# A change to a kernel

A Trainium2 kernel in raw Bass. Each change is traced through the code before it is run; then its result is given, and at the end why.

## The inputs

From the reference program:

~~~python
D_MODEL = 1024
BATCH = 1
SEQ = 256
DEPTH = 1
DEC_BATCH = 1
DEC_SEQ = 512
PAST_LEN = 128
N_META = 16
EPS = 1e-6
D_FF = 2816
SSD_D_INNER = D_MODEL
SSD_HEADDIM = 64
SSD_HEADS = SSD_D_INNER // SSD_HEADDIM
SSD_GROUPS = 4
SSD_STATE = 128
SSD_CONV = 5
SSD_CHUNK = 128
SSD_GN = SSD_GROUPS * SSD_STATE
SSD_CONV_DIM = SSD_D_INNER + 2 * SSD_GN
HG_WIDTH = D_MODEL
HG_HEADDIM = 128
HG_HEADS = HG_WIDTH // HG_HEADDIM
HG_CHUNK = 64
IN_WIDTHS = (SSD_D_INNER, SSD_CONV_DIM, 2 * SSD_HEADS, HG_WIDTH, 2 * HG_WIDTH, HG_WIDTH, HG_WIDTH, 2 * D_MODEL)
IN_COLS = sum(IN_WIDTHS)
kernel_name = 'hybrid_ssd_hgrn2_bidir_encoder'
_drawn_inputs = setup_inputs
def setup_inputs(seed: int = 0) -> dict:
    key = jax.random.key(seed)
    ks = jax.random.split(key, 26)
    nrm = lambda k, shape, scale: jax.random.normal(k, shape, jnp.float32) * scale
    gain = lambda k, shape: 1.0 + 0.05 * jax.random.normal(k, shape, jnp.float32)
    dt0 = jnp.exp(jax.random.uniform(ks[0], (DEPTH, 2, SSD_HEADS), jnp.float32, np.log(1e-3), np.log(1e-1)))
    return {
        'x_prompt': nrm(ks[1], (BATCH, SEQ, D_MODEL), 1.0),
        'x_sample': nrm(ks[2], (DEC_BATCH, DEC_SEQ, D_MODEL), 1.0),
        'meta_tokens': nrm(ks[3], (N_META, D_MODEL), 1.0),
        'ffn1_norm': gain(ks[4], (DEPTH, D_MODEL)),
        'ffn1_w_gate_up': nrm(ks[5], (DEPTH, D_MODEL, 2 * D_FF), D_MODEL ** -0.5),
        'ffn1_w_down': nrm(ks[6], (DEPTH, D_FF, D_MODEL), D_FF ** -0.5),
        'mix_norm': gain(ks[7], (DEPTH, D_MODEL)),
        'w_in': nrm(ks[8], (DEPTH, D_MODEL, IN_COLS), D_MODEL ** -0.5),
        'ssd_conv_w': nrm(ks[9], (DEPTH, SSD_CONV, SSD_CONV_DIM), SSD_CONV ** -0.5),
        'ssd_conv_b': nrm(ks[10], (DEPTH, SSD_CONV_DIM), 0.02),
        'ssd_dt_bias': dt0 + jnp.log(-jnp.expm1(-dt0)),
        'ssd_a_log': jnp.log(jax.random.uniform(ks[11], (DEPTH, 2, SSD_HEADS), jnp.float32, 1.0, 16.0)),
        'ssd_d': gain(ks[12], (DEPTH, SSD_HEADS)),
        'ssd_norm': gain(ks[13], (DEPTH, SSD_D_INNER)),
        'ssd_w_proj': nrm(ks[14], (DEPTH, SSD_D_INNER, D_MODEL), SSD_D_INNER ** -0.5),
        'hg_lb_table': nrm(ks[15], (2, DEPTH + 1, HG_WIDTH), 0.1),
        'hg_norm': gain(ks[16], (DEPTH, HG_WIDTH)),
        'hg_w_proj': nrm(ks[17], (DEPTH, HG_WIDTH, D_MODEL), HG_WIDTH ** -0.5),
        'w_out': nrm(ks[18], (DEPTH, D_MODEL, D_MODEL), D_MODEL ** -0.5),
        'ffn2_norm': gain(ks[19], (DEPTH, D_MODEL)),
        'ffn2_w_gate_up': nrm(ks[20], (DEPTH, D_MODEL, 2 * D_FF), D_MODEL ** -0.5),
        'ffn2_w_down': nrm(ks[21], (DEPTH, D_FF, D_MODEL), D_FF ** -0.5),
        'final_norm': gain(ks[22], (D_MODEL,)),
    }
def setup_inputs(seed=0):
    import zlib
    import numpy as np
    out = dict(_drawn_inputs(seed))
    spreads = {}
    factors = {'ssd_conv_b': 3.891,
     'ssd_d': 5.606,
     'hg_lb_table': 8.0,
     'hg_norm': 4.17,
     'ffn2_norm': 3.323}
    for name, (base, spread) in spreads.items():
        noise = np.random.default_rng([zlib.crc32(name.encode()), seed]).standard_normal(out[name].shape)
        drawn = base * np.exp(spread * noise) if base else spread * noise
        out[name] = __import__('jax').numpy.asarray(drawn.astype(out[name].dtype))
    for name, factor in factors.items():
        out[name] = (out[name] * factor).astype(out[name].dtype)
    return out
~~~

## The kernel

This version passes the check below. Parts that the changes do not touch are left out, as marked.

~~~python
from contextlib import ExitStack
import concourse.bass as bass
from concourse import mybir
P = 128
F32 = mybir.dt.float32
F32R = mybir.dt.float32r
I32 = mybir.dt.int32
ALU = mybir.AluOpType
ACT = mybir.ActivationFunctionType
D = 1024
KT = D // P
D_FF = 2816
N_META, N_P, N_S = 16, 256, 512
NT = N_META + N_P + N_S
NX = N_P + N_S
# ... lines 16 to 19 left out
BANK = 512
PC = 2 * BANK - NT
SPLIT = NT - BANK
# ... lines 23 to 25 left out
PLAIN = 2
PAIRS = 4
GROUPS_W = (D_FF // P - PLAIN) // PAIRS
# ... lines 29 to 34 left out
HK = KT // 2
# ... lines 36 to 38 left out
NC = NX // P
CP = N_P // P
# ... lines 41 to 57 left out
def unit(nf, p, m, last=False):
    return ALL_UNITS * nf + 1 + len(WINO) * p + KT * (p // PAIRS) + WINO.index(m) - (last and p == PAIRS - 1 and m in ("M3", "M4"))
def down_unit(nf, d, last=False):
# ... lines 61 to 63 left out
        self.eng, self.sem, self.n, self.stride, self.i, self.start = eng, sem, 0, 0, None, 0
# ... lines 65 to 67 left out
    def wait(self, back=0):
# ... lines 69 to 75 left out
def build(nc, x_prompt, x_sample, meta_tokens, ffn1_norm, ffn1_w_gate_up, ffn1_w_down, mix_norm, w_in,
# ... lines 77 to 79 left out
    with ctx:
        def sb(name, shape, dt=F32, where=ctx):
            return where.enter_context(nc.sbuf_tensor(name, shape, dt))
        def sem(name):
            return ctx.enter_context(nc.semaphore(name))
        xh = sb("xh", [P, KT, NT], F32R)
        xl = sb("xl", [P, KT, NT], F32R)
        raw = [sb(f"raw{s}", [P, KT, P]) for s in range(2)]
        whi = [sb(f"whi{s}", [P, KT, P], F32R) for s in range(2)]
        wlo = [sb(f"wlo{s}", [P, KT, P], F32R) for s in range(2)]
        vec_a = sb("vec_a", [P, P])
        vec_b = sb("vec_b", [P, 6 * KT])
        ident = sb("ident", [P, P])
        ones = sb("ones", [P, P])
        strict = [sb(f"strict{d}", [P, P], F32R) for d in range(2)]
        incl = [sb(f"incl{d}", [P, P]) for d in range(2)]
        incl64 = [sb(f"incl64{d}", [P, P]) for d in range(2)]
        eps = sb("eps", [P, 1])
        lb = sb("lb", [P, 2, KT])
        oml = sb("oml", [P, 2, KT])
        lbs = sb("lbs", [P, 4, 2, KT])
        dtb = sb("dtb", [P, 2, HEADS])
        alog = sb("alog", [P, 2, HEADS])
        aneg = sb("aneg", [P, 2, HEADS])
        dt_t = sb("dt_t", [P, NC + 1, 2, HEADS])
        da_t = sb("da_t", [P, NC + 1, 2, HEADS])
        da_hi = sb("da_hi", [P, NC, 2, HEADS], F32R)
        da_lo = sb("da_lo", [P, NC, 2, HEADS], F32R)
        w_t = sb("w_t", [P, NC + 1, 2, HEADS])
        cd_t = sb("cd_t", [P, NC, 2, HEADS])
# ... lines 110 to 115 stand in the diff
        acc = work[:, 4 * NT:5 * NT]
        rx = [work[:, D * n:D * (n + 1)].rearrange("p (t m) -> p t m", m=P) for n in range(2)]
        sx = [work[:, 2 * D + HK * P * n:2 * D + HK * P * (n + 1)].rearrange("p (t m) -> p t m", m=P) for n in range(2)]
        r1, r2 = [work[:, 3 * D + NT // 2 * n:3 * D + NT // 2 * (n + 1)] for n in range(2)]
# ... lines 120 to 123 left out
        norm_w = {n: vec_b[:, KT * k:KT * (k + 1)] for k, n in enumerate(["ffn1", "mix", "ssd", "hg", "ffn2", "final"])}
        def scope(make):
            with ExitStack() as s:
                return make(lambda name, shape, dt=F32: sb(name, shape, dt, s))
        def ffn_mem(new, t, H):
            tokens = lambda n: new(f"{n}{t}", [P, 4, HK, H], F32R)
# ... lines 130 to 137 left out
        f2 = scope(lambda new: ffn_mem(new, 2, NX // 2))
        f1["ts"] = scope(lambda new: [new("pad_t", [P, (KT + 2 + 2 * PAIRS) * NT + 4 * HK * NT // 2]), new("ts1", [P, 4, HK, NT // 2])])[1]
        f2["ts"] = scope(lambda new: [new("pad_u", [P, KT, NT]), new("ts2", [P, 4, HK, NX // 2])])[1]
        f3 = scope(lambda new: dict(_pad=new("pad_y", [P, KT + 2, NT]), y=[new(f"y{c}", [P, D]) for c in range(NC)]))
        f0 = scope(lambda new: dict(_pad=new("pad_x", [P, KT + 2, NT]), x=[new(f"x{n}", [P, D]) for n in range(7)],
                                    xs=new("xs", [P, D]), va=new("va", [P, P]), vf=new("vf", [KT, P]), vb=new("vb", [5 * KT, P]),
# ... lines 144 to 179 left out
        gate, prod = zs, ys
        back = [v[:, 0:NX] for v in (rs, acc)]
        hg, hq = zs, ys
        dif, osq = rs, acc[:, 0:NX]
        slot = [ctx.enter_context(nc.psum_tensor(f"slot{s}", [P, 2 * BANK], F32)) for s in range(2)]
        aux2 = [ctx.enter_context(nc.psum_tensor(f"aux{s}", [P, 2 * BANK], F32)) for s in range(2)]
        out_ps = slot + aux2
        turn_ps = [slot[0], slot[1], slot[0], aux2[0], aux2[1], aux2[0], aux2[1]]
        aux = [aux2[b // 2][:, BANK * (b % 2):BANK * (b % 2 + 1)] for b in range(4)]
        h_spill = nc.dram_tensor("h_spill", (P, KT, NX), F32, kind="Internal").ap()
        m_spill = nc.dram_tensor("m_spill", (KT, P, NX), F32, kind="Internal").ap()
        vec_in = sem("vec_in")
        vf_in, vf_mm, vf_ok = sem("vf_in"), sem("vf_mm"), sem("vf_ok")
        const_ok = sem("const_ok")
# ... lines 194 to 204 left out
        sq_ok, acc_ok = sem("sq_ok"), sem("acc_ok")
        norm_mm, rs_ln, rs_ok = sem("norm_mm"), sem("rs_ln"), sem("rs_ok")
        tmp_ok, xh_ok = sem("tmp_ok"), sem("xh_ok")
# ... lines 208 to 210 left out
        gu_in = [[sem(f"g_in{b}"), sem(f"u_in{b}")] for b in range(2)]
        dn_in = [sem(f"dn_in{h}") for h in range(4)]
        sx_ok, q_hi, q_lo, q_mm = sem("sx_ok"), sem("q_hi"), sem("q_lo"), sem("q_mm")
        r1_ok, r2_ok, r3_ok, u_ok = sem("r1_ok"), sem("r2_ok"), sem("r3_ok"), sem("u_ok")
# ... lines 215 to 221 stand in the diff
        dt_mm, dt_abs, dt_exp, dt_ok, dt_sum, dt_dec, dt_all = (
            sem(n) for n in ("dt_mm", "dt_abs", "dt_exp", "dt_ok", "dt_sum", "dt_dec", "dt_all"))
        z_ok, conv_ok, co_ok, tr_mm, tr_ok = (sem(n) for n in ("z_ok", "conv_ok", "co_ok", "tr_mm", "tr_ok"))
        gat_ok, xw_ok, up_mm, up_ok = sem("gat_ok"), sem("xw_ok"), sem("up_mm"), sem("up_ok")
# ... lines 226 to 236 left out
        out_mm, out_ok, out_done = sem("out_mm"), [sem("out_ok0"), sem("out_ok1")], sem("out_done")
# ... lines 238 to 248 left out
        H_END = [sum(map(len, H_BANKS[:u + 1])) for u in range(len(H_BANKS))]
        X_TILES = [(meta_tokens, 0, N_META, 0)] + [(x_prompt[0], P * c, P, N_META + P * c) for c in range(CP)] + \
            [(x_sample[0], P * c, P, N_META + N_P + P * c) for c in range(NC - CP)]
# ... lines 252 to 259 stand in the diff
            r = RING[v % 4] ^ (2 * (J_FF2 % 2) if v >= ALL_UNITS else 0)
            return w[r // 2][:, HK * (r % 2):HK * (r % 2 + 1), :]
        def operand(m, b):
            g, u = raw_gu[b]
            return {"M1": g[:, 0:HK, :], "M2": g[:, HK:KT, :], "M4": u[:, HK:KT, :], "M5": sx[0], "M6": sx[1], "M7": sx[0],
                    "M3": sx[1]}[m]
        def down_raw(d):
            return raw[d % 4 // 2][:, HK * (d % 2):HK * (d % 2 + 1), :]
        def opens(G):
            return G[1] is None and G[0] == 0
        def over_groups(eng, body):
            body((0, None), False)
            with eng.Fori(1, GROUPS_W - 1) as g:
                body((0, g), False)
            body((GROUPS_W - 1, None), True)
# ... lines 275 to 281 left out
        def _(sp):
# ... lines 283 to 288 left out
            for n, (src, r, k, _) in enumerate(X_TILES):
# ... lines 290 to 297 left out
            def ffn(j0, _m, _c0, w_gu, w_down):
                nf = 1 if j0 else 0
                up = w_gu[:, D_FF:]
                def pair_in(p, G):
                    for q, w in enumerate((w_gu, up)):
# ... lines 303 to 307 left out
                sp.wait_ge(tf_ok, 4 * HK * (nf + 1))
# ... lines 309 to 359 left out
            for n, c in enumerate(OUT_ORDER):
                dst = y_prompt[0] if c < CP else y_sample[0]
                r = P * c if c < CP else P * (c - CP)
                sp.wait_ge(out_ok[n in OUT_DVE], out_count(n))
                sp.dma_start(dst[r:r + P, :], f3["y"][c][:, :]).then_inc(out_done, 16)
            sp.wait_ge(out_done, 16 * NC)
        @block.tensor
        def _(pe):
# ... lines 368 to 389 left out
            def norm_sum(n, c0):
                pe.wait_ge(acc_ok, ACC[n] + 9)
                for u, v in halves(c0):
                    mm = pe.matmul(aux2[0][:, PC + u:PC + v], ones[:, :], acc[:, u:v], start=True, stop=True)
                mm.then_inc(norm_mm, 1)
            def half_sum(r, u, e, count, done):
                pe.wait_ge(acc_ok, ACC[r] + count)
                pe.matmul(aux2[0][:, PC + u:PC + e], ones[:, :], acc[:, u:e], start=True, stop=True).then_inc(done, 1)
            def ffn(j0, m, c0, nf):
# ... lines 399 to 414 left out
                def pair(p, G, last):
# ... lines 416 to 420 left out
                    if p == 0 and opens(G):
                        pe.wait_ge(tl_ok, 4 * HK * (nf + 1))
# ... lines 423 to 437 left out
                def down_half(d, v, u, e, G, done):
                    for t in range(PAIRS):
                        down_ready(t, G)
                        for n, (w, x) in enumerate(((whi, m["ah"]), (whi, m["al"]), (wlo, m["ah"]))):
                            mm = pe.matmul(slot[d % 2][:, PC + u:PC + e], quarter(w, v)[:, t, :], x[:, t, u:e],
                                           start=(t == 0 and n == 0), stop=(t == PAIRS - 1 and n == 2))
                    mm.then_inc(done, 1)
                def down(d, G, last):
                    v = down_unit(nf, d, last)
                    wait(pe, q_lo, UNITS, v + 1, G)
                    wait(pe, dn_free[d % 2], HK, HK * GROUPS_W * nf + d // 2, G)
# ... lines 449 to 451 left out
                    for t in range(PAIRS):
                        down_ready(t, G)
                        for n, (w, x) in enumerate(((whi, m["ah"]), (whi, m["al"]), (wlo, m["ah"]))):
                            for u, e in halves(c0):
                                mm = pe.matmul(slot[d % 2][:, PC + u:PC + e], quarter(w, v)[:, t, :], x[:, t, u:e],
# ... lines 457 to 465 left out
                def closing(G):
                    r = 4 if j0 else 1
                    for d in (KT - 2, KT - 1):
                        wait(pe, q_lo, UNITS, down_unit(nf, d, True) + 1, G)
                        wait(pe, dn_free[d % 2], HK, HK * GROUPS_W * nf + d // 2, G)
# ... lines 471 to 477 stand in the diff
                    job(KT, xh, xl, c0, 0, j0 + 1)
                for s in range(2, 2 * PLAIN):
                    job(KT, xh, xl, c0, 0, j0 + s)
                pe.wait_ge(rs_ok, 4 if j0 else 1)
# ... lines 482 to 498 left out
            def opening(b, u, v, base):
                pe.wait_ge(w_hi, b + 1)
                for w, x, ready in ((whi, xh, fx_hi), (wlo, xh, fx_hi), (whi, xl, fx_lo)):
                    if w is wlo:
                        low_ready(pe, b)
                    for t in range(KT):
                        pe.wait_ge(ready, base + t + 1)
                        mm = pe.matmul(slot[b][:, PC + u:PC + v], w[b][:, t, :], x[:, t, u:v],
# ... lines 507 to 513 left out
            opening(0, 0, SPLIT, 0)
            for n in range(4, len(X_TILES)):
                turned(n)
            opening(1, 0, SPLIT, 0)
# ... lines 518 to 521 left out
            opening(0, SPLIT, NT, KT).then_inc(dense_done, 1)
            for n, (_, _, k, t) in enumerate(X_TILES):
                pe.wait_ge(dg_ok, n + 1)
                mm = pe.matmul(aux2[0][:, PC + t:PC + t + k], ones[0:k, :], f0["dg"][0:k, n, 0:k], start=True, stop=True)
            mm.then_inc(norm_mm, 1)
            opening(1, SPLIT, NT, KT).then_inc(dense_done, 1)
            ffn(0, f1, 0, 0)
            for b in range(2):
                pe.wait_ge(dn_free[b], HK * GROUPS_W)
# ... lines 531 to 555 left out
            def dt_turn():
                pe.wait_ge(rs_ln, 2)
# ... lines 558 to 710 left out
            def hg_outputs(j, i=None):
# ... lines 712 to 723 left out
                for p in range(NC):
# ... lines 725 to 731 left out
                    for u in range(2):
                        c, t = 2 * p + u, N_META + P * p + 64 * u
                        for d in range(2):
                            if d == 1 and c in (2 * CP - 1, 2 * NC - 1):
# ... lines 736 to 739 left out
            def hg_sums(j, i=None):
                pe.wait_ge(osq_ok, lin(j + 1, 2, i))
                for u, v in halves(N_META):
                    mm = pe.matmul(aux2[0][:, PC + u:PC + v], ones[:, :], osq[:, u - N_META:v - N_META], start=True, stop=True)
# ... lines 744 to 769 left out
            with pe.Fori(0, KT // 2) as i:
                for c in range(2):
                    job(KT, m_b["hi"], m_b["lo"], N_META, -N_META, J_PB + KT + c, 2, i, (pa_hi, pa_lo, KT + 1))
            with pe.Fori(0, KT // 2) as i:
# ... lines 774 to 792 stand in the diff
            def split(s, n=0, i=None, k=KT):
                act.wait_ge(raw_in[s % 2], lin(16 * (s // 2 + 1), 8 * n, i))
                if s >= 2 or i is not None:
                    act.wait_ge(dense_done, lin(s - 1, n, i))
                act.activation(whi[s % 2][:, 0:k, :], raw[s % 2][:, 0:k, :], ACT.Copy).then_inc(w_hi, 1)
            def read_out(s, n=0, i=None, dst=None, func=ACT.Copy, c0=0):
                act.wait_ge(dense_done, lin(s + 1, n, i))
                act.activation(dst, slot[s % 2][:, PC + c0:], func).then_inc(slot_free[s % 2], 1)
            def rms(r, c0):
                act.preload_act_table_set("natural_log")
                act.wait_ge(norm_mm, r + 1)
                act.activation(rs[:, c0:], aux2[0][:, PC + c0:], ACT.Ln, bias=eps[:, 0:1], scale=1.0 / D).then_inc(rs_ln, 1)
                act.wait_ge(rs_ln, r + 1)
                act.activation(rs[:, c0:], rs[:, c0:], ACT.Exp, scale=-0.5).then_inc(rs_ok, 1)
            def normed(t, base, u, v):
                act.wait_ge(tmp_ok, base + t + 1)
                act.activation(xh[:, t, u:v], nb[t % 4][:, u:v], ACT.Copy).then_inc(xh_ok, 1)
            def rms_half(u, v, summed, count, ln, ok):
                act.preload_act_table_set("natural_log")
                act.wait_ge(summed, count)
# ... lines 813 to 818 stand in the diff
            def scaled(h, w, t, u, v):
                act.activation(xh[:, t, u:v], h[:, t, u:v], ACT.Copy, scale=norm_w[w][:, t:t + 1]).then_inc(fx_hi, 1)
            def t_input(m, w, d, c0, nf):
                if d >= 2:
                    act.wait_ge(tf_ok, 4 * (HK * nf + d - 1))
                act.activation(xf[d % 2][:, c0:], m["h"][:, d, c0:], ACT.Copy, scale=norm_w[w][:, d:d + 1]).then_inc(xf_ok, 1)
            def ffn(j0, m, c0, r, nf):
# ... lines 826 to 832 left out
                def plain_high(n):
                    j = j0 + 2 * n + 1
                    act.wait_ge(slot_free[j % 2], j // 2 + 1)
                    act.activation(m["ah"][:, n, c0:], m["p"][:, c0:], ACT.Copy).then_inc(a_hi_ok, 1)
                def t_high(d):
                    for k in range(4):
                        act.wait_ge(tf_ok, 4 * (HK * nf + d) + k + 1)
                        act.activation(m["th"][:, k, d, :], m["ts"][:, k, d, :], ACT.Copy).then_inc(th_ok, 1)
# ... lines 841 to 843 left out
                def high(p, m_, G, last=False):
# ... lines 845 to 853 left out
                    act.activation(quarter(whi, v), operand(m_, n % 2), ACT.Copy).then_inc(q_hi, 1)
                def down_high(d, G, last):
                    v = down_unit(nf, d, last)
                    free(v, G)
                    wait(act, dn_in[d % 4], 32, 16 * (2 * GROUPS_W * nf + d // 4 + 1), G)
                    act.activation(quarter(whi, v), down_raw(d), ACT.Copy).then_inc(q_hi, 1)
                def highs(p, G):
                    for q, part_, ok, done in ((two_, slice(mid, NT), p2_ok, h2_ok), (one_, slice(c0, mid), p1_ok, h1_ok)):
                        wait(act, ok, PAIRS, pairs0 + p + 1, G)
                        act.activation(m["ah"][:, p, part_], m["p"][:, q], ACT.Copy).then_inc(done, 1)
                def pair(p, G, last):
# ... lines 865 to 875 left out
                    act.activation(r2[:, 0:NT - mid], aux[a][:, 0:NT - mid], ACT.Copy).then_inc(r2_ok, 1)
# ... lines 877 to 880 left out
                    act.activation(m["p"][:, two_], aux[a][:, 0:NT - mid], ACT.Copy).then_inc(r3_ok, 1)
# ... lines 882 to 888 left out
                def first_sum(p, v, G):
                    wait(act, q_mm, UNITS, v + 1, G)
                    wait(act, g1_ok, PAIRS, pairs0 + p, G)
                    act.activation(r1[:, 0:NT - mid], aux[p % 2][:, 0:NT - mid], ACT.Copy).then_inc(r1_ok, 1)
# ... lines 893 to 901 left out
                    for m_ in ("M2", "M6", "M5"):
                        high(PAIRS, m_, G)
                def closing(G):
                    q = 0 if r == 1 else 1
# ... lines 906 to 911 stand in the diff
                        squared(d - 4)
                    for d in (KT - 4, KT - 3):
                        squared(d)
# ... lines 915 to 927 stand in the diff
                first = (0, None)
                if j0:
                    split(j0 + 1)
                    act.wait_ge(dense_done, j0)
# ... lines 932 to 963 left out
            for k, v in enumerate((mix_norm, ssd_norm, hg_norm, ffn2_norm)):
# ... lines 965 to 994 left out
            act.activation(lbs[:, 1:3, :, :], lbs[:, 1:3, :, :], ACT.Exp).then_inc(lb_exp, 1)
            act.activation(aneg[:, :, :], alog[:, :, :], ACT.Exp).then_inc(lb_exp, 1)
# ... lines 997 to 1005 left out
            def dt_exponent():
                act.wait_ge(dt_abs, 1)
                act.activation(m_dt[2][:, :, :, :], m_dt[2][:, :, :, :], ACT.Exp, scale=-1.0).then_inc(dt_exp, 1)
            def dt_decays():
                act.wait_ge(dt_sum, 1)
                act.activation(w_t[:, 0:NC, :, :], aux[1][:, 0:192].rearrange("p (c d h) -> p c d h", d=2, h=HEADS), ACT.Exp).then_inc(dt_dec, 1)
                act.activation(cd_t[:, :, :, :], aux[1][:, 192:384].rearrange("p (c d h) -> p c d h", d=2, h=HEADS), ACT.Exp).then_inc(dt_dec, 1)
                act.activation(w_t[0:N_META, META, 0, :], aux[1][0:N_META, 384:400], ACT.Exp).then_inc(dt_dec, 1)
                act.activation(ec_t[:, :, :, :], aux[2][:, 0:192].rearrange("p (c d h) -> p c d h", d=2, h=HEADS), ACT.Exp).then_inc(dt_dec, 1)
            def convolved(c, G):
                wait(act, conv_ok, 4, c + 1, G)
                act.activation(m_s["co"][c][:, :], m_s["ca"][:, :], ACT.Silu, bias=m_s["gw"][:, TAPS, c:c + 1]).then_inc(co_ok, 1)
            def ssd_split(c, G):
                split(J_SSD + 6 * G[0] + c + 1, 6, G[1])
            def ssd_read(c, G):
# ... lines 1021 to 1031 left out
                act.activation(b[:, 4 + SPLIT + N_META:4 + SPLIT + N_META + N_S], p[:, SPLIT:], ACT.Copy).then_inc(slot_free[s % 2], 1)
            def ssd_turn(G):
                for n in range(NC + 2):
# ... lines 1035 to 1038 left out
                    act.activation(m_s["xbt"][0:k, n, :], aux[n % 2][0:k, 0:3 * P], ACT.Copy).then_inc(tr_ok, 1)
# ... lines 1040 to 1047 left out
            def ssd_step(k, G):
                for u in S_STEPS[k][0]:
                    wait(act, seg_mm, 2 * NC, u + 1, G)
                    wait(act, y_mm, 4, Y_STEP[(u - 4) // 2] if u >= 4 else 0, G)
                    act.activation(m_s["e"][u % 4][:, :, :], aux[u % 3].rearrange("p (h t) -> p h t", h=HPG), ACT.Exp).then_inc(exp_ok, 1)
# ... lines 1053 to 1084 left out
            def parts(hi, src, ready):
                act.wait_ge(ready, KT)
                for t in range(KT):
                    act.activation(hi[:, t, :], src[:, t, :], ACT.Copy).then_inc(pa_hi, 1)
# ... lines 1089 to 1111 left out
            def hg_log(j, d, i=None):
# ... lines 1113 to 1115 left out
                act.activation(f[:, N_META * d:], f[:, N_META * d:], ACT.Ln).then_inc(ln_ok, 1)
            def hg_exps(j, d, i=None):
# ... lines 1118 to 1120 left out
                act.activation(q[0][:, N_META:], b[:, N_META:], ACT.Exp).then_inc(e_ok, 1)
                act.wait_ge(d_ok, lin(2 * (2 * j + d) + 1, 8, i))
                act.activation(q[1][:, N_META:], dif[:, N_META:], ACT.Exp).then_inc(e_ok, 1)
                act.activation(q[2][:, N_META:], dif[:, N_META:], ACT.Exp, scale=-1.0).then_inc(e_ok, 1)
            def hg_end_exp(j, d, i=None):
                f = m_h["s"][j % 2][d]
                act.wait_ge(d_ok, lin(2 * (2 * j + d) + 2, 8, i))
                act.activation(m_h["q"][d][3][:, N_META * d:], f[:, N_META * d:], ACT.Exp).then_inc(e_ok, 1)
# ... lines 1129 to 1150 left out
            def hg_rms(j, i=None):
                act.preload_act_table_set("natural_log")
                act.wait_ge(os_mm, lin(j + 1, 2, i))
                act.activation(osq, aux2[0][:, PC + N_META:], ACT.Ln, bias=eps[:, 0:1], scale=1.0 / P).then_inc(ors_ln, 1)
                act.wait_ge(ors_ln, lin(j + 1, 2, i))
                act.activation(osq, osq, ACT.Exp, scale=-0.5).then_inc(ors_ok, 1)
# ... lines 1157 to 1204 left out
            def merged(c, i):
                act.wait_ge(mg_ok, lin(c + 1, 2, i))
                act.activation(m_b["mh"][:, c:c + 1, :] if i is None else m_b["mh"][:, bass.ds(i * 2 + c, 1), :], prod[c], ACT.Copy).then_inc(mh_ok, 1)
# ... lines 1208 to 1211 left out
            for t in range(KT):
                split(J_WO + t + 1)
                act.wait_ge(slot_free[(J_WO + t) % 2], (J_WO + t) // 2 + 1)
                scaled(f2["h"], "ffn2", t, N_META, NT)
                square(f2["h"][:, t, N_META:], t % 2, 3, N_META, t)
# ... lines 1217 to 1227 stand in the diff
            def one(ins):
                own.add(ins)
                own.wait()
            def squares_sum(r, c0, b, t, n=0, i=None):
                dve.wait_ge(sq_ok, lin(SQ[r] + t + 1, n, i))
                dve.wait_ge(acc_ok, lin(ACC[r] + 1 + t, n, i))
                dve.tensor_tensor(acc[:, c0:], acc[:, c0:], sq[b][:, c0:], ALU.add).then_inc(acc_ok, 1)
            def half_squares(r, k, u, v):
                dve.wait_ge(sq_ok, SQ[r] + 7 + k)
                dve.wait_ge(acc_ok, ACC[r] + 7 + k)
                dve.tensor_tensor(acc[:, u:v], acc[:, u:v], sq[k % 2][:, u:v], ALU.add).then_inc(acc_ok, 1)
            def clear_sum(r, used):
                dve.wait_ge(*used)
                dve.memset(acc[:, :], 0.0).then_inc(acc_ok, 1)
            def normed(h, w, base, u, v):
# ... lines 1243 to 1245 left out
                for t in range(KT):
                    if base == 0 and t in (1, 2):
                        half_squares(1, 1 + t, 0, SPLIT)
                    if t >= 4:
                        dve.wait_ge(xl_ok, base + t - 3)
                    dve.scalar_tensor_tensor(nb[t % 4][:, u:v], h[:, t, u:v], norm_w[w][:, t:t + 1], rs[:, u:v],
                                             ALU.mult, ALU.mult).then_inc(tmp_ok, 1)
# ... lines 1253 to 1255 left out
            def low_scaled(h, w, t, u, v, n):
                dve.wait_ge(fx_hi, n)
                dve.scalar_tensor_tensor(xl[:, t, u:v], h[:, t, u:v], norm_w[w][:, t:t + 1], xh[:, t, u:v].bitcast(F32),
# ... lines 1259 to 1267 left out
            def t_sums(m, w, d, c0, nf):
                mid = (c0 + NT) // 2
                one_, two_ = slice(c0, mid), slice(mid, NT)
                x1, h2, w2 = xf[d % 2], m["h"][:, d + HK, :], norm_w[w][:, d + HK:d + HK + 1]
                t1, t3, t2, t4 = (m["ts"][:, k, d, :] for k in range(4))
                n = 4 * (HK * nf + d)
                dve.wait_ge(xf_ok, HK * nf + d + 1)
# ... lines 1275 to 1280 left out
            def ffn(j0, m, c0, r, nf):
# ... lines 1282 to 1287 left out
                def plain_gate(n):
                    j = j0 + 2 * n
                    dve.wait_ge(dense_done, j + 1)
                    dve.tensor_tensor(m["t"][:, c0:], slot[j % 2][:, PC + c0:], rs[:, c0:], mul).then_inc(slot_free[j % 2], 1)
                def plain_scale(n):
                    dve.wait_ge(gs_ok, PLAIN * nf + n + 1)
                    dve.tensor_tensor(m["t"][:, c0:], m["t"][:, c0:], rs[:, c0:], mul).then_inc(gr_ok, 1)
                def plain_up(n):
# ... lines 1296 to 1300 left out
                    dve.tensor_tensor(m["p"][:, c0:], m["t"][:, c0:], slot[j % 2][:, PC + c0:], mul).then_inc(slot_free[j % 2], 1)
# ... lines 1302 to 1306 left out
                def t_low(d):
                    for k in range(4):
                        dve.wait_ge(th_ok, 4 * (HK * nf + d) + k + 1)
                        dve.tensor_tensor(m["tl"][:, k, d, :], m["ts"][:, k, d, :], m["th"][:, k, d, :].bitcast(F32), sub).then_inc(tl_ok, 1)
                def plain_down(c):
                    j = j0 + 2 * PLAIN + c
                    dve.wait_ge(dense_done, j + 1)
                    hm = m["h"][:, c, c0:]
                    dve.scalar_tensor_tensor(hm, slot[j % 2][:, PC + c0:], 0.5, hm, mul, add).then_inc(slot_free[j % 2], 1)
# ... lines 1316 to 1324 left out
                def sums(p, which, G):
                    g, u = raw_gu[p % 2]
                    n = 4 * (pairs0 + p)
                    if which == 1:
                        wait(dve, gu_in[p % 2][1], 32, 16 * (pairs0 // 2 + p // 2 + 1), G)
                        wait(dve, q_lo, UNITS, unit(nf, p - 1, "M7") + 1, G) if p or not opens(G) else None
                        dve.tensor_tensor(sx[0], u[:, 0:HK, :], u[:, HK:KT, :], add).then_inc(sx_ok, 1)
                    elif which == 2:
                        wait(dve, gu_in[p % 2][0], 32, 16 * (pairs0 // 2 + p // 2 + 1), G)
                        wait(dve, sx_ok, 4 * PAIRS, n + 1, G)
                        dve.tensor_tensor(sx[1], sx[0], g[:, 0:HK, :], sub).then_inc(sx_ok, 1)
                    elif which == 3:
                        wait(dve, q_lo, UNITS, unit(nf, p, "M5") + 1, G)
                        dve.tensor_tensor(sx[0], g[:, 0:HK, :], u[:, 0:HK, :], sub).then_inc(sx_ok, 1)
                    else:
                        wait(dve, q_lo, UNITS, unit(nf, p, "M6") + 1, G)
                        dve.tensor_tensor(sx[1], g[:, HK:KT, :], sx[1], sub).then_inc(sx_ok, 1)
# ... lines 1342 to 1350 left out
                def lows(p, G):
                    n = pairs0 + p
                    for c, high_, done, ready in ((two_, h2_ok, l2_ok, p2_ok), (one_, h1_ok, l1_ok, p1_ok)):
                        wait(dve, ready, PAIRS, n + 1, G)
                        wait(dve, high_, PAIRS, n + 1, G)
                        dve.tensor_tensor(m["al"][:, p, c], m["p"][:, c], m["ah"][:, p, c].bitcast(F32), sub).then_inc(done, 1)
                def gate(p, bank, part_, sum_ready, v, added, scaled_, G):
# ... lines 1358 to 1363 left out
                    dve.tensor_tensor(m["t"][:, c], m["t"][:, c], rs[:, c], mul).then_inc(scaled_, 1)
# ... lines 1365 to 1392 left out
                def down(d, G, last):
# ... lines 1394 to 1399 left out
                    hm = m["h"][:, d, c0:]
                    dve.scalar_tensor_tensor(m["t"][:, c0:], slot[b][:, PC + c0:], 0.5, rs[:, c0:], mul, mul).then_inc(dn_free[b], 1)
                    wait(dve, dn_free[b], HK, k, G)
                    dve.tensor_tensor(hm, hm, m["t"][:, c0:], add).then_inc(dh_ok, 1)
# ... lines 1404 to 1424 left out
                def closing(G):
# ... lines 1426 to 1432 left out
                    for u, v in ((SPLIT, NT), (c0, SPLIT)):
                        for c in range(2):
                            d, b = KT - 2 + c, c
                            hm = m["h"][:, d, u:v]
                            if u == SPLIT:
                                dve.wait_ge(half_mm, 2 * q + c + 1)
                            else:
                                dve.wait_ge(q_mm, units0 + ALL_UNITS - 1 + c)
                            freed, count = (cl_ok, 2 * q + c + 1) if u == SPLIT else (dn_free[b], HK * GROUPS_W * (nf + 1))
                            dve.wait_ge(dh_ok, downs0 + KT * GROUPS_W - 2)
                            if k:
                                dve.wait_ge(hb_ok, 4 * q + k)
                            dve.scalar_tensor_tensor(m["t"][:, u:v], slot[b][:, PC + u:PC + v], 0.5, rs[:, u:v], mul, mul).then_inc(freed, 1)
                            dve.wait_ge(freed, count)
                            dve.tensor_tensor(hm, hm, m["t"][:, u:v], add).then_inc(hb_ok, 1)
# ... lines 1448 to 1453 left out
                dve.wait_ge(rs_ok, r)
# ... lines 1455 to 1523 left out
            dve.wait_ge(rsb_ok, 1)
            normed(f1["h"], "mix", 0, SPLIT, NT)
            dve.wait_ge(rs_ok, 2)
# ... lines 1527 to 1533 left out
            dve.wait_ge(tmp_ok, 2 * KT)
            dve.wait_ge(dense_done, J_DT + 1)
            dve.tensor_copy(raw_dt[:, :], slot[J_DT % 2][0:32, PC:]).then_inc(slot_free[J_DT % 2], 1)
# ... lines 1537 to 1664 left out
            def weighted(G):
# ... lines 1666 to 1668 left out
                for q in range(2):
                    one(dve.tensor_tensor(rs[:, N_META:], ys[q], ys[q], ALU.mult))
                    wait(dve, acc_ok, 2, ACC[2] + 1 + q, G)
                    dve.tensor_tensor(acc[:, N_META:], acc[:, N_META:], rs[:, N_META:], ALU.add).then_inc(acc_ok, 1)
                    wait(dve, acc_ok, 2, ACC[2] + 2 + q, G)
# ... lines 1674 to 1725 left out
            dve.wait_ge(rs_ok, 3)
            with dve.Fori(0, KT // 2) as i:
                own.enter(i, 2)
                for c in range(2):
# ... lines 1730 to 1735 left out
                    dve.tensor_tensor(prod[c], ga, slot[j % 2][:, PC + N_META:], ALU.mult).then_inc(slot_free[j % 2], 1)
# ... lines 1737 to 1857 left out
            with dve.Fori(0, KT // 2) as i:
                for c in range(2):
# ... lines 1860 to 1863 left out
                    dve.tensor_tensor(prod[c], m_g["ga"][:, bass.ds(i * 2 + c, 1), :], slot[j % 2][:, PC + N_META:], ALU.mult).then_inc(slot_free[j % 2], 1)
# ... lines 1865 to 1873 left out
            for t in range(KT):
                j = J_WO + t
                hm = f2["h"][:, t, N_META:]
                dve.wait_ge(dense_done, j + 1)
                dve.scalar_tensor_tensor(hm, slot[j % 2][:, PC + N_META:], 1.0, hm, ALU.mult, ALU.add).then_inc(slot_free[j % 2], 1)
                dve.wait_ge(slot_free[j % 2], j // 2 + 1)
                low_scaled(f2["h"], "ffn2", t, N_META, NT, 2 * KT + t + 1)
                squares_sum(3, N_META, t % 2, t)
# ... lines 1882 to 1898 stand in the diff
            def low(s, n=0, i=None, k=KT):
                pool.wait_ge(w_hi, lin(s + 1, n, i))
                pool.tensor_tensor(wlo[s % 2][:, 0:k, :], raw[s % 2][:, 0:k, :], whi[s % 2][:, 0:k, :].bitcast(F32), ALU.subtract).then_inc(w_lo, 1)
            def plain_lows(j0):
# ... lines 1903 to 1907 left out
            pool.memset(ones[:, :], 1.0)
            pool.memset(eps[:, :], EPS)
# ... lines 1910 to 1915 left out
            for d in range(2):
                sg = 1 - 2 * d
                src = ones[:, :]
# ... lines 1919 to 1928 left out
            pool.memset(eps[:, :], EPS).then_inc(const_ok, 1)
            def lows(s, count):
                with pool.Fori(0, count // 2) as i:
                    low(s, 2, i)
                    low(s + 1, 2, i)
                if count % 2:
                    low(s + count - 1)
# ... lines 1936 to 1938 left out
            pool.wait_ge(dh_ok, KT * GROUPS_W - 2)
            pool.wait_ge(hb_ok, 4)
# ... lines 1941 to 1943 left out
            def ssd_weighted(G):
                wait(pool, gat_ok, 2, 2, G)
                wait(pool, up_mm, len(S_UPD) // 2, 0, G)
                for n, (d, c) in enumerate(S_UPD):
# ... lines 1948 to 2005 left out
            pool.dma_start(f2["h"][:, :, N_META:], h_spill).then_inc(spill_in, 16)
# ... lines 2007 to 2028 left out
~~~

## The check

Each version is built for the chip and then run in the instruction-level simulator with its race detector on. The run must end, and the outputs must be finite and agree with the reference within bounds. A version can fail by a data race, a semaphore race, a deadlock, NaN or inf, wrong values, a read of memory that it has not written, or a refusal by the build. The simulator fills memory that was never written with NaN and refuses most reads of bytes that still belong to an earlier tile.

## Change 1, to the kernel above

~~~diff
--- before.py
+++ after.py
@@ -110,6 +110,7 @@
         ec_t = sb("ec_t", [P, NC, 2, HEADS])
         drow = sb("drow", [P, HEADS])
         rs = sb("rs", [P, NT])
+        rst = sb("rst", [P, NC])
         work = sb("work", [P, 5 * NT])
         tmp = [work[:, NT * n:NT * (n + 1)] for n in range(2)]
         sq = [work[:, NT * n:NT * (n + 1)] for n in (2, 3)]
@@ -215,7 +216,7 @@
         g1_ok, t1_ok, s1_ok, p1_ok, h1_ok, l1_ok = (sem(n) for n in ("g1_ok", "t1_ok", "s1_ok", "p1_ok", "h1_ok", "l1_ok"))
         g2_ok, t2_ok, s2_ok, p2_ok, h2_ok, l2_ok = (sem(n) for n in ("g2_ok", "t2_ok", "s2_ok", "p2_ok", "h2_ok", "l2_ok"))
         dn_free, dh_ok, cl_ok = [sem("dn_free0"), sem("dn_free1")], sem("dh_ok"), sem("cl_ok")
-        half_mm, hb_ok, nb_mm = sem("half_mm"), sem("hb_ok"), sem("nb_mm")
+        half_mm, hb_ok, nb_mm, fw_ok = sem("half_mm"), sem("hb_ok"), sem("nb_mm"), sem("fw_ok")
         rsb_ln, rsb_ok, xl_ok = sem("rsb_ln"), sem("rsb_ok"), sem("xl_ok")
         spill_out, spill_in = sem("spill_out"), sem("spill_in")
         dve_step, act_step, pool_step = sem("dve_step"), sem("act_step"), sem("pool_step")
@@ -252,8 +253,8 @@
         FFNS = [(0, f1, 0, ffn1_w_gate_up[0], ffn1_w_down[0]), (J_FF2, f2, N_META, ffn2_w_gate_up[0], ffn2_w_down[0])]
         ACC, SQ = {1: 0, 2: 11, 3: 20, 4: 29}, {1: 0, 3: 10, 4: 18}
         OUT_ORDER = [2, 3, 4, 5, 0, 1]
-        OUT_BANK = [0, 1, 3, 2, 0, 1]
-        OUT_DVE = (3, 4)
+        OUT_BANK = [3, 2, 1, 3, 2, 1]
+        OUT_DVE = (0, 2, 3, 5)
         def out_count(n):
             return sum((m in OUT_DVE) == (n in OUT_DVE) for m in range(n + 1))
         def quarter(w, v):
@@ -471,7 +472,8 @@
                         down_half(d, down_unit(nf, d, True), SPLIT, NT, G, half_mm)
                     down_half(KT - 2, down_unit(nf, KT - 2, True), c0, SPLIT, G, q_mm)
                     down_half(KT - 1, down_unit(nf, KT - 1, True), c0, SPLIT, G, q_mm)
-                    half_sum(r, SPLIT, NT, 9, nb_mm)
+                    if not j0:
+                        half_sum(r, SPLIT, NT, 9, nb_mm)
                 if j0:
                     job(KT, xh, xl, c0, 0, j0, ready=(fx_hi, fx_lo, 2 * KT + 1), late=True)
                     norm_sum(3, c0)
@@ -774,19 +776,30 @@
                 for c in range(2):
                     job(KT, m_b["mh"], m_b["ml"], N_META, -N_META, J_WO + c, 2, i, (mh_ok, ml_ok, 1))
             ffn(J_FF2, f2, N_META, 1)
-            for b in range(2):
-                pe.wait_ge(dn_free[b], 2 * HK * GROUPS_W)
-            half_sum(4, N_META, SPLIT, 11, norm_mm)
-            for n, c in enumerate(OUT_ORDER):
-                if n == 3:
-                    pe.wait_ge(rs_ok, 5)
-                if n >= 4:
-                    pe.wait_ge(out_ok[n - 4 in OUT_DVE], out_count(n - 4))
+            def token_sums(chunks, count, done):
+                pe.wait_ge(acc_ok, ACC[4] + count)
+                for c in chunks:
+                    u = N_META + P * c
+                    mm = pe.matmul(slot[0][:, c:c + 1], acc[:, u:u + P], ones[:, 0:1], start=True, stop=True)
+                mm.then_inc(done, 1)
+            def turned_out(n):
+                c = OUT_ORDER[n]
+                if n == 2:
+                    pe.wait_ge(dn_free[1], 2 * HK * GROUPS_W)
+                if n >= 3:
+                    pe.wait_ge(out_ok[n - 3 in OUT_DVE], out_count(n - 3))
+                u = N_META + P * c
                 for t in range(KT):
-                    pe.wait_ge(tmp_ok, 2 * KT + (KT if c < CP else 0) + t + 1)
-                    u = N_META + P * c
+                    pe.wait_ge(fw_ok, t + 1 + (2 if c < CP and t >= KT - 2 else 0))
                     mm = pe.transpose(out_ps[OUT_BANK[n]][:, P * t:P * (t + 1)], f2["h"][:, t, u:u + P], ident[:, :])
                 mm.then_inc(out_mm, 1)
+            turned_out(0)
+            token_sums(range(CP, NC), 9, nb_mm)
+            turned_out(1)
+            turned_out(2)
+            token_sums(range(CP), 11, norm_mm)
+            for n in range(3, NC):
+                turned_out(n)
         @block.scalar
         def _(act):
             own = Tally(act, act_step)
@@ -813,6 +826,15 @@
                 act.activation(rs[:, u:v], aux2[0][:, PC + u:PC + v], ACT.Ln, bias=eps[:, 0:1], scale=1.0 / D).then_inc(ln, 1)
                 act.wait_ge(ln, count)
                 act.activation(rs[:, u:v], rs[:, u:v], ACT.Exp, scale=-0.5).then_inc(ok, 1)
+            def token_roots(u, v, summed, count, ln, ok):
+                act.preload_act_table_set("natural_log")
+                act.wait_ge(summed, count)
+                act.activation(rst[:, u:v], slot[0][:, u:v], ACT.Ln, bias=eps[:, 0:1], scale=1.0 / D).then_inc(ln, 1)
+                act.wait_ge(ln, count)
+                act.activation(rst[:, u:v], rst[:, u:v], ACT.Exp, scale=-0.5).then_inc(ok, 1)
+            def weigh(d, u, v):
+                hm = f2["h"][:, d, u:v]
+                act.activation(hm, hm, ACT.Copy, scale=norm_w["final"][:, d:d + 1]).then_inc(fw_ok, 1)
             def square(src, b, r, c0, t, n=0, i=None):
                 act.wait_ge(acc_ok, lin(ACC[r] + t, n, i))
                 act.activation(sq[b][:, c0:], src, ACT.Square).then_inc(sq_ok, 1)
@@ -906,6 +928,8 @@
                     def squared(d):
                         act.wait_ge(dh_ok, (KT * GROUPS_W - 2) * nf + KT * (GROUPS_W - 1) + d + 1)
                         square(m["h"][:, d, c0:], d % 2, r, c0, d)
+                        if nf:
+                            weigh(d, c0, NT)
                     down_high(3, G, True)
                     for d in range(4, KT):
                         down_high(d, G, True)
@@ -915,13 +939,18 @@
                     def square_half(c, u, v):
                         act.wait_ge(acc_ok, ACC[r] + 6 + c)
                         act.activation(sq[c][:, u:v], m["h"][:, KT - 2 + c, u:v], ACT.Square).then_inc(sq_ok, 1)
+                        if nf:
+                            weigh(KT - 2 + c, u, v)
                     for c in range(2):
                         act.wait_ge(hb_ok, 4 * q + c + 1)
                         square_half(c, SPLIT, NT)
                     if j0 + FFN_JOBS < JOBS:
                         act.wait_ge(q_mm, units0 + ALL_UNITS - 1)
                         split(j0 + FFN_JOBS)
-                    rms_half(SPLIT, NT, nb_mm, q + 1, rsb_ln, rsb_ok)
+                    if nf:
+                        token_roots(CP, NC, nb_mm, q + 1, rsb_ln, rsb_ok)
+                    else:
+                        rms_half(SPLIT, NT, nb_mm, q + 1, rsb_ln, rsb_ok)
                     for c in range(2):
                         act.wait_ge(hb_ok, 4 * q + 3 + c)
                         square_half(c, c0, SPLIT)
@@ -1217,11 +1246,15 @@
                 if t < 2 or t > HK and t < KT - 1:
                     t_input(f2, "ffn2", t if t < 2 else t - 3, N_META, 1)
             ffn(J_FF2, f2, N_META, 4, 1)
-            rms_half(N_META, SPLIT, norm_mm, 5, rs_ln, rs_ok)
-            for n, c in enumerate(OUT_ORDER):
-                if n not in OUT_DVE:
-                    act.wait_ge(out_mm, n + 1)
-                    act.activation(f3["y"][c][:, :], out_ps[OUT_BANK[n]][:, :], ACT.Copy).then_inc(out_ok[0], 1)
+            def put_out(n):
+                c = OUT_ORDER[n]
+                act.wait_ge(out_mm, n + 1)
+                act.activation(f3["y"][c][:, :], out_ps[OUT_BANK[n]][:, :], ACT.Copy, scale=rst[:, c:c + 1]).then_inc(out_ok[0], 1)
+            act.wait_ge(rsb_ok, 2)
+            put_out(1)
+            token_roots(0, CP, norm_mm, 5, rs_ln, rs_ok)
+            act.wait_ge(rs_ok, 5)
+            put_out(4)
         @block.vector
         def _(dve):
             own = Tally(dve, dve_step)
@@ -1882,17 +1915,13 @@
                 if t >= HK:
                     t_sums(f2, "ffn2", t - HK, N_META, 1)
             ffn(J_FF2, f2, N_META, 4, 1)
-            for u, v, ok, count in ((SPLIT, NT, rsb_ok, 2), (N_META, SPLIT, rs_ok, 5)):
-                dve.wait_ge(ok, count)
-                for t in range(KT):
-                    if u == SPLIT and t in (1, 2):
-                        half_squares(4, 1 + t, N_META, SPLIT)
-                    h = f2["h"][:, t, u:v]
-                    dve.scalar_tensor_tensor(h, h, norm_w["final"][:, t:t + 1], rs[:, u:v], ALU.mult, ALU.mult).then_inc(tmp_ok, 1)
+            for c in range(2):
+                half_squares(4, 2 + c, N_META, SPLIT)
             for n, c in enumerate(OUT_ORDER):
                 if n in OUT_DVE:
+                    dve.wait_ge(rs_ok if c < CP else rsb_ok, 5 if c < CP else 2)
                     dve.wait_ge(out_mm, n + 1)
-                    dve.tensor_copy(f3["y"][c][:, :], out_ps[OUT_BANK[n]][:, :]).then_inc(out_ok[1], 1)
+                    dve.tensor_scalar(f3["y"][c][:, :], out_ps[OUT_BANK[n]][:, :], rst[:, c:c + 1], None, ALU.mult).then_inc(out_ok[1], 1)
         @block.gpsimd
         def _(pool):
             own = Tally(pool, pool_step)
~~~

### Trace

1. The hunks, in order.
 - `rst`, `[P, NC]` F32 in SBUF, 24 bytes per partition, is added.
 - Semaphore `fw_ok` is added.
 - `OUT_BANK` becomes `[3, 2, 1, 3, 2, 1]` and `OUT_DVE` becomes `(0, 2, 3, 5)`.
 - PE closing: `half_sum(r, SPLIT, NT, 9, nb_mm)` runs only for the first FFN.
 - PE tail: the `dn_free[0]` wait goes. `token_sums` writes `slot[0]` columns 0..5, and `turned_out` waits on `fw_ok`.
 - ACT: `token_roots` and `weigh` are added. The closing calls them for `nf` = 1, and the tail uses `put_out`.
 - DVE tail: the in-place normalising is removed, two `half_squares` stay, and the copies become `tensor_scalar` with `rst`.

2. Values. The old path computed h * w * rs and then transposed. The new path transposes h * w and scales each row by `rst[:, c:c + 1]`. After the transpose a partition is a token of chunk c, so the scalar must be per token. The matmul has stationary `acc[:, u:u + P]` and moving `ones[:, 0:1]`. Its output is acc.T @ ones, `[128, 1]`, one sum per token in column c. Ln with scale 1/D and eps, then Exp with -0.5, matches `rms_half`. The squares are read before `weigh` in both call sites, so the sum is of the unweighted h. Values close.

3. `fw_ok` counts. `squared(d)` runs for d = 0..5, giving 1..6. The halves SPLIT:NT of d = 6, 7 give 7, 8, and the halves c0:SPLIT give 9, 10. PE waits `t + 1 + (2 if c < CP and t >= KT - 2 else 0)`. For c = 2, t = 7 that is 8; for c = 0, t = 6 and 7 it is 9 and 10. SPLIT = 784 - 512 = 272, which is 16 + 2 * 128, so chunks 0, 1 end at SPLIT and chunk 2 starts there. All chunk boundaries agree.

4. Does `weigh` collide with DVE on h? For d <= 5, `squared` waits for the final `dh_ok`. For d = 6, 7 in SPLIT:NT, ACT waits `hb_ok` 5, 6, while DVE may be adding c0:SPLIT, which are disjoint columns. The other half waits `hb_ok` 7, 8. The square reading h and the in-place write are both on ACT, with no wait between them. Closed against DVE.

5. Transpose destinations. `out_ps` is slot0, slot1, aux2[0], aux2[1]. n = 0 writes aux2[1] and n = 1 writes aux2[0], now without a `dn_free` wait. Can an FFN reader of aux be live? `fw_ok` 1 follows `dh_ok` of the last group, whose down matmuls consumed `ah` and `al` of all pairs. The printed aux reads, such as the copies into `r1`, `r2` and `m["p"]`, feed those. The last-group `half_sum` into aux2[0] is gone for j0. n = 2 writes slot[1] and waits `dn_free[1]` >= 2 * 4 * 5 = 40, whose last increment is the DVE read of c0:SPLIT, c = 1. The SPLIT:NT read of that slot was waited through `cl_ok` on DVE earlier.
 n = 3 reuses bank index 3 after n = 0 (`out_ok[1]` >= 1), n = 4 reuses 2 after n = 1 (`out_ok[0]` >= 1), n = 5 reuses 1 after n = 2 (`out_ok[1]` >= 2). All correct.

6. `slot[0]`. PC = 1024 - 784 = 240, so tokens 16:272 sit in columns 256:512, bank 0, and the sums go to columns 0..5 of that same bank. Is the last DVE read of `slot[0]` bank 0 (u = c0, c = 0) finished when `token_sums(range(CP, NC), 9, nb_mm)` writes? The skill's PSUM page makes two engines on one bank and quadrant a collision even at disjoint columns. The only guard is `acc_ok` >= 29 + 9 = 38. That value is reached by the clear (30), squares 0..5 (36) and the two SPLIT:NT `half_squares` (37, 38). If these stand after the whole `for u, v` loop on DVE, the read was already waited by `dve.wait_ge(freed, count)`. If they stand between the halves, the read is unordered. Lines 1448 to 1453, where they must be, are left out. The old waits on both `dn_free` semaphores preceded a sum requiring 40, so they do not settle the position. A placement between the halves would hold up the c0:SPLIT work on ACT's squares; the placement after the loop is the natural one. This stays open as the main risk.

7. The second `token_sums` writes columns 0, 1 while ACT could be reading columns 2..5. It needs `acc_ok` 40, hence DVE `half_squares` k = 2, 3, which wait `sq_ok` SQ + 9 and + 10. Those come from ACT's `square_half(c, c0, SPLIT)`, issued after `token_roots(CP, NC, ...)`, whose Ln was waited by `act.wait_ge(ln, count)`. Ordered. The several `start=True` matmuls in one bank clear only bits, not data, by the PSUM page, so columns survive. Columns 0, 1 are read after `norm_mm` 5.

8. Counts. `norm_mm` gets one increment from the chunk 0, 1 sums, as the old half sum gave, so 5 holds. `nb_mm` reaches 2 = q + 1. `rsb_ln`, `rsb_ok` reach 2 and `rs_ln`, `rs_ok` reach 5. In the tail, ACT waits `rsb_ok` 2 before `put_out(1)` and `rs_ok` 5 before `put_out(4)`. DVE waits `rsb_ok` for c = 2, 4, 5 and `rs_ok` for c = 1. Every `rst` column is written before it is read.

9. Deadlock. PE `turned_out(0)` needs `fw_ok` 8, given by ACT before `token_roots`. The sums need DVE 38, which needs the SPLIT:NT squares already issued. ACT then gets `nb_mm` 2, squares the first halves, and DVE reaches 40. PE passes `turned_out(1)` and `(2)`, with no dependence on outputs, then the second sums. `turned_out(3)` needs DVE's n = 0, which needs `out_mm` 1 and `rsb_ok` 2. ACT's `put_out(1)` needs `out_mm` 2. `put_out(4)` needs `out_mm` 5, after `out_ok[0]` 1. No cycle.

10. `f3["y"]` overlays FFN storage past h (`_pad` of KT + 2 rows). ACT's first write to it follows its `hb_ok` 8 wait, hence DVE's last add into h. DVE's write follows its own adds. PE operand reads precede `out_mm`. SP's store waits use `out_count`: DVE 1, 2, 3, 4 and ACT 1, 2. Closed on the printed lines.

11. Legality. ACT Copy with a `[P, 1]` scale is an ordinary per-partition scale operand, and reads of PSUM by ACT and DVE are legal. `tensor_scalar` takes an F32 `[P, 1]` scalar. The N = 1 matmul is plain F32 into one bank. `rst` adds 24 bytes.

12. Weighing. Values, counts, bank reuse and progress all close. The riskiest access is the first `token_sums` write into bank 0 of `slot[0]`, held only by `pe.wait_ge(acc_ok, ACC[4] + count)`; with the SPLIT:NT `half_squares` after the DVE closing loop it is ordered. If they are not, a data race is what would be met first. The forecast is a pass, with B as the alternative.

Verdict before the run: it passes the check (chance of passing: 71 in 100).

### Result

The version failed with a data race.

~~~text
PsumBankConflict: PSUM bank conflict (core 0): PE WRITE(slot0) and the earlier DVE READ(slot0) both use PSUM bank 0, partitions 0-31, and nothing orders them: the earlier instruction is DVE instruction #2322 and engine PE is only synchronized with DVE instructions through #2321.
Prior Instruction I-16959 : DVE TensorScalarPtr wait:S[hb_ok]>=6 out=[dt.float32@gate2_set+16:[[784, 128], [1, 256]]] in=[dt.float32@slot0_set+256:[[1024, 128], [1, 256]], 0.5, dt.float32@rs_set+16:[[784, 128], [1, 256]]] op0=AluOpType.mult reverse0=False op1=AluOpType.mult reverse1=False apply_transpose=False is_tensor_scalar_addr=False is_scalar_tensor_tensor=True is_tensor_tensor_scan=False negate_second_output=False  update:S[dn_free0]++1
Current Instruction I-10013 :  PE Matmult wait:S[acc_ok]>=38 out=[dt.float32@slot0_set+2:[[1024, 128], [1, 1]]] in=[dt.float32@ones_set:[[128, 128], [1, 1]], dt.float32@work_set+3408:[[3920, 128], [1, 128]]] start_tensor_calc=True stop_tensor_calc=True tile_size=(128, 128) tile_position=(0, 0) 
~~~

## Trying a fix

Step 6 found this fault. DVE's read from `slot0_set+256`, updating `dn_free0`, is #2322; `acc_ok` 38 orders PE's write at `slot0_set+2` only through #2321. The removed `dn_free[0]` wait set it off; the repair tried here orders that read before the sums.

~~~diff
--- before.py
+++ after.py
@@ -795,4 +795,5 @@
                 mm.then_inc(out_mm, 1)
             turned_out(0)
+            pe.wait_ge(dn_free[0], 2 * HK * GROUPS_W)
             token_sums(range(CP, NC), 9, nb_mm)
             turned_out(1)
~~~

The last increment of `dn_free[0]`, to 2 * 4 * 5 = 40, comes from the very read in the message, so both calls of `token_sums` follow it. That read needs closing matmuls already issued and `hb_ok` 6, not `nb_mm`, so no cycle arises. `turned_out(2)` already guards `slot[1]`. The remaining risk is a second fault in the later transposes or the `y` overlay; the printed counts make a pass likely. Chance of passing: 86 in 100.

The patched version passed the check.

The run confirms that with `dn_free[0]` at 40 before the first `token_sums`, the conflict is gone and no second fault shows; the patched version was not run on a chip. The patch cures the fault and leaves the rest of the change in place. It gives up an overlap: the first sums, and `turned_out(1)` queued behind them, can no longer run ahead of that read.

## Why change 1 failed

A count orders only what stands before the increment that it reaches. Before the change, the tail waited on both `dn_free` semaphores before anything entered a slot, and the half sums went to `aux2[0]`.

A chip can be harmed. By the skill's PSUM page, two engines in one bank and quadrant at once raise `PSUM_COLLISION` even at disjoint columns, and the read can return wrong data. Whether they overlap there is not run.

The trace in hindsight. Step 6 met the exact pair and the exact guard, then leaned on a guess: "the placement after the loop is the natural one". The run shows that `acc_ok` 38 does not cover the read, so the second SPLIT:NT `half_squares`, which raises `acc_ok` to 38, stands before that read on DVE. It needs ACT's square after `hb_ok` 6, so its place is between the halves, although its lines are left out.

The printed code pointed that way. ACT squares SPLIT:NT after `hb_ok` 5 and 6, takes the roots on `nb_mm`, and waits `hb_ok` 7 and 8 after that. This split lets the first sum overlap the second half of the work. The argument that the squares would hold up c0:SPLIT is no ordering.

The diff also kept `dn_free[1]` for `slot[1]` in `turned_out` while `slot[0]` lost its wait. The tail's earlier `fw_ok` 8 does not help: it rests on `hb_ok` 6, which is also what the read waits for. Step 12 said that bank reuse closes, which is false for the first write of the sums into `slot[0]`, and forecast a pass with that access open. Step 7's order for the second `token_sums` holds.

To carry over. When a change sends a new matmul output into a PSUM bank that another engine was draining and drops the wait on the drain's semaphore, name the last read of that bank and follow its increment, or one ordered after it, to the matmul's wait; a count of other work serves only where its increment is shown to come after that read.
